# A change to a kernel

A Trainium2 kernel in Tile. Each change is traced through the code before it is run; then its result is given, and at the end why.

## The inputs

From the reference program:

~~~python
D_MODEL = 1024
BATCH = 1
SEQ = 1024
DEPTH = 2
GRID_W = 64
CTX_LEN = 256
D_FF = 4 * D_MODEL
EPS = 1e-6
N_EVEN = (DEPTH + 1) // 2
N_ODD = DEPTH // 2
MLSTM_HEADS = 6
MLSTM_DH = 128
D_A = MLSTM_HEADS * MLSTM_DH
D_B = D_MODEL - D_A
FNET_GROUPS = 4
FNET_GC = D_B // FNET_GROUPS
MLSTM_CHUNK = 64
QK_CONV_W = 3
EVEN_IN = 4 * D_A + 4 * MLSTM_HEADS + D_B
DIFF_HEADS = 6
DIFF_DH = 64
DIFF_DV = 2 * DIFF_DH
D_C = DIFF_HEADS * DIFF_DV
D_D = D_MODEL - D_C
CONV_W = 31
ODD_IN = 3 * D_C + 2 * D_D
Q_BLOCK = 128
ROPE_BASE = 10000.0
kernel_name = "hybrid_mlstm_fnet_diffattn_conformer_dit"
_first_inputs = setup_inputs
_narrow_inputs = setup_inputs
~~~

The reference program's inputs, by name, type and shape:

~~~text
x: float32 [1, 1024, 1024]
c: float32 [1, 1024]
ctx: float32 [1, 256, 1024]
c_ctx: float32 [1024]
w_mod: float32 [2, 1024, 6144]
b_mod: float32 [2, 6144]
g_norm: float32 [2, 2, 1024]
w_in_even: float32 [1, 1024, 3352]
b_gate: float32 [1, 24]
w_qk_conv: float32 [1, 3, 1536]
g_mlstm_head: float32 [1, 768]
w_out_even: float32 [1, 1024, 1024]
w_in_odd: float32 [1, 1024, 2816]
lam_p: float32 [1, 4, 64]
g_subln: float32 [1, 128]
w_dw: float32 [1, 31, 256]
g_conv_ln: float32 [1, 256]
b_conv_ln: float32 [1, 256]
w_out_odd: float32 [1, 1024, 1024]
w_ff1: float32 [2, 1024, 4096]
w_ff2: float32 [2, 4096, 1024]
g_final: float32 [1024]
~~~

## The kernel

This version passes the check below. Parts that the changes do not touch are left out, as marked.

~~~python
import math
from contextlib import ExitStack, nullcontext
import numpy as np
import concourse.bass as bass
from concourse import mybir
from concourse.masks import make_identity
F32 = mybir.dt.float32
F32R = mybir.dt.float32r
AF = mybir.ActivationFunctionType
ALU = mybir.AluOpType
PSUM = bass.MemoryType.PSUM
DRAM = bass.MemoryType.DRAM
ADD, SUB, MUL, MAX, MIN = ALU.add, ALU.subtract, ALU.mult, ALU.max, ALU.min
P = 128
D = 1024
KT = D // P
T_LAT, T_CTX = 1024, 256
NTOK = T_LAT + T_CTX
NCH = NTOK // P
EPS = 1e-6
TBS = [(0, 512), (512, 512), (1024, 256)]
HB = 3
OUT1 = (6, 7, 0, 1, 2, 3, 4, 5)
# ... lines 24 to 29 stand in the diff
def body(tc, A, out):
    with ExitStack() as es:
        trunk(tc, es, A, out)
def flat(t):
    return t.rearrange("p a b c -> p (a b c)")
def trunk(tc, es, A, out):
    nc = tc.nc
    act, dve, pool, pe, sp = nc.scalar, nc.vector, nc.gpsimd, nc.tensor, nc.sync
    cst = es.enter_context(tc.tile_pool(name="cst", bufs=1))
    wp = es.enter_context(tc.tile_pool(name="wp", bufs=1))
    ap_ = es.enter_context(tc.tile_pool(name="acts", bufs=1))
    psa = es.enter_context(tc.tile_pool(name="psa", bufs=3, space=PSUM))
    psb_stack = es.enter_context(ExitStack())
    cur = {"psb": psb_stack.enter_context(tc.tile_pool(name="psb", bufs=4, space=PSUM))}
    dram = es.enter_context(tc.tile_pool(name="dram", bufs=1, space=DRAM))
    def f(ap):
        return ap.bitcast(F32)
    ident = cst.tile([P, P], F32, name="ident")
    make_identity(nc, ident)
    ones = cst.tile([P, P], F32, name="ones")
    nc.any.memset(ones, 1.0)
    oneD = cst.tile([P, 1], F32, name="oneD")
    nc.any.memset(oneD, 1.0 / D)
    vec = cst.tile([P, NVEC], F32, name="vec")
    sp.dma_start(vec, A["vec"])
    def col(i):
        return vec[:, i:i + 1]
    def acc(w=512):
        t = psa.tile([P, 512], F32, tag="acc", name="acc")
        return t[:, :w]
    def aux(name="aux"):
        return cur["psb"].tile([P, 512], F32, tag="aux", name=name)
    def lone():
        return cur["psb"].tile([P, 512], F32, tag="lone", bufs=1, name="lone")
    def wstage(src, shape):
        st = wp.tile([P, 1024], F32, tag="st", bufs=3, name="st")
        n = int(np.prod(shape))
        v = st[:, :n]
        if len(shape) == 2:
            v = v.rearrange("p (a b) -> p a b", b=shape[1])
        sp.dma_start(v, src)
        return v
    nsplit = [0]
    def wsplit(v, shape, pl=None, tag="wa", bufs=3):
        pl = pl or wp
        n = int(np.prod(shape))
        hi = pl.tile([P, 1024], F32R, tag=tag + "h", bufs=bufs, name=tag + "h")[:, :n]
        lo = pl.tile([P, 1024], F32R, tag=tag + "l", bufs=bufs, name=tag + "l")[:, :n]
        if len(shape) == 2:
            hi = hi.rearrange("p (a b) -> p a b", b=shape[1])
            lo = lo.rearrange("p (a b) -> p a b", b=shape[1])
        act.copy(hi, v)
        dve.tensor_sub(lo, v, f(hi))
        return hi, lo
    def wload(src, shape, pl=None, tag="wa", bufs=3):
        return wsplit(wstage(src, shape), shape, pl, tag, bufs)
    def actpair(tb, pl=None, pre="a", bufs=(32, 8)):
        pl = pl or ap_
        if tb == 2:
            t = pl.tile([P, 512], F32R, tag=pre + "2", bufs=bufs[1], name=pre + "2")
            return t[:, :256], t[:, 256:]
        t = pre + "5"
        hi = pl.tile([P, 512], F32R, tag=t, bufs=bufs[0], name=t)
        lo = pl.tile([P, 512], F32R, tag=t, bufs=bufs[0], name=t)
        return hi, lo
    def mm3(ps, lhs, rhs, first, last):
        (lh, ll), (rh, rl) = lhs, rhs
        pe.matmul(ps, lh, rh, start=first, stop=False)
        pe.matmul(ps, lh, rl, start=False, stop=False)
        pe.matmul(ps, ll, rh, start=False, stop=last)
    def strm(tb):
        return 1 if tb == 2 else 0
    def proj(ps, w, h, order=range(KT)):
# ... lines 103 to 113 left out
    def mod_half(l, ch, h, st_fn, bank):
        ps = bank()
        for k in range(KT):
            v = st_fn(A["w_mod"][l, k, :, ch, h * 512:(h + 1) * 512]).rearrange("p (t j i) -> p t j i", j=4, i=32)
# ... lines 118 to 128 left out
    def mod_steps_dve(l, ch, ns, load, nk):
        b0 = V_BM + (l * 6 + ch) * 8
        for q in range(4):
            sc = cst.tile([P, 512], F32, tag="dg", name="sc")
            av = [cst.tile([P, 256], F32, tag="mt", name="av"), sc[:, 0:256]]
            for k0 in range(0, KT, nk):
                w = load(A["w_mod"][l, k0:k0 + nk, :, ch, q * 256:(q + 1) * 256].rearrange("k p c -> p k c"), (nk, 256))
                for k in range(k0, k0 + nk):
# ... lines 137 to 141 left out
                    yield
# ... lines 143 to 152 left out
            yield
# ... lines 154 to 158 left out
    def sq_acc(tmp, x, k, tot):
        w = x.shape[-1]
        if k == 0:
            act.activation(tot[:, :w], x, AF.Square)
        else:
            s = tmp()
            act.activation(s[:, :w], x, AF.Square)
# ... lines 166 to 168 left out
    def rstd_steps(tot, w, scale_col, aux=aux):
# ... lines 170 to 180 left out
        yield
        pe.matmul(pr[:, :w], ones, dg[:, :n, :], start=True, stop=True)
        yield pr
    def rstd_of(*a):
        *_, pr = rstd_steps(*a)
        return pr
    later = []
    def norm_later(tot, w, bank, sink):
        def steps():
            yield 3
            st = rstd_steps(tot, w, oneD, bank)
            next(st)
            yield 5
            sink(next(st))
        g = steps()
        later.append([next(g), g])
    def passed(us):
        for e in list(later):
            e[0] -= us
            if e[0] <= 0:
                e[0] = next(e[1], None)
                if e[0] is None:
                    later.remove(e)
    def drain():
        while later:
            passed(100)
    def norm_apply(tmp, x, r, l, n, k, s, tb):
        w = x.shape[-1]
# ... lines 209 to 211 left out
        hi, lo = actpair(tb)
        act.activation(hi, t, AF.Identity, bias=b)
        dve.scalar_tensor_tensor(lo, t, b, f(hi), ADD, SUB)
        return hi, lo
    hT = {}
    eg = ExitStack()
    pf4 = eg.enter_context(tc.tile_pool(name="four", bufs=1, side="right", reuse_waits="tile"))
    bg = pf4.tile([P, 24], F32, name="bg")
    sp.dma_start(bg, A["b_gate"].partition_broadcast(P))
    with tc.tile_pool(name="start", bufs=1) as p0, tc.tile_pool(name="startw", bufs=1) as p0w:
        xs = {(k, tb): p0.tile([P, TBS[tb][1]], F32, name=f"x{k}_{tb}") for tb in (0, 1, 2) for k in range(KT)}
        def tmp():
            return p0.tile([P, 512], F32, tag="tmp", bufs=8, name="tmp")
        def st0(src):
            t = p0w.tile([P, 512], F32, tag="wm", bufs=8, name="wm")
            sp.dma_start(t, src)
            return t
        def load_xs(tb):
            o, w = TBS[tb]
            for k in range(KT):
                sp.dma_start(xs[k, tb], A["xT"][:, k, o:o + w])
# ... lines 233 to 243 left out
        for h in (0, 1):
            mod_half(0, 1, h, st0, aux)
            for a, b in ((0, 3), (3, 6), (6, 8))[2 * h:2 * h + 2]:
                wgf.append(wload(A["w_gf"][:, a:b, :], (b - a, 280)))
# ... lines 248 to 250 left out
        for tb in (1, 2):
            load_xs(tb)
        for tb in (1, 2):
            apply0(tb, rstd0(tb), range(KT))
    rb = dram.tile([3, NCH, 2, 2, 2, P], F32, name="rb")
    dc = dram.tile([12, NCH], F32, name="dc")
    hraw = dram.tile([6, P, NTOK], F32, name="hraw")
    og = dram.tile([6, P, NTOK], F32, name="og")
    yf = dram.tile([2, P, NTOK], F32, name="yf")
# ... lines 260 to 266 left out
        tb, off = (c // 4, c % 4 * P) if c < 8 else (2, (c - 8) * P)
        return tb, off
    QS = P ** -0.5
    with ExitStack() as em, eg:
# ... lines 271 to 274 left out
        sp.dma_start(chd, A["chd"])
# ... lines 276 to 278 left out
        for c, ks in [(c, (0, 1, 2, 3)) for c in range(3)] + [(c, (4, 5, 6, 7)) for c in range(3)] + \
                [(c, range(KT)) for c in range(3, NCH)]:
            tb, off = tok(c)
            if c not in gps:
                gps[c] = acc(280)
            ps = gps[c]
            for k in ks:
                w = wgf[k // 3]
                mm3(ps, tuple(t[:, off:off + P] for t in hT[k, tb]), (w[0][:, k % 3, :], w[1][:, k % 3, :]),
# ... lines 288 to 290 left out
            with tc.high_priority():
                dve.tensor_add(G[:, c, :], ps[:, 0:24], bg)
                act.copy(fh[:, c, :], ps[:, 24:280])
# ... lines 294 to 365 left out
        def to_rb(kind, t):
            for d in range(2):
                for g in range(3):
                    a = 32 * d + 2 * g
                    sp.dma_start(rb[g, :, kind, d].rearrange("c h t -> h c t"), ch(t)[a:a + 2])
        for d in range(2):
            sp.dma_start(dc[6 * d:6 * d + 6, :], dcy[32 * d:32 * d + 6, :])
        sp.dma_start(decb, dc.partition_broadcast(P))
# ... lines 374 to 384 left out
        def qk_tile(dst, h, hh, wcol):
            w = wload(A["w_qk0"][wcol], (KT, P))
# ... lines 387 to 389 left out
            for tb, (o, n) in enumerate(TBS):
                ps = acc(n)
                proj(ps, w, [hT[k, tb] for k in range(KT)])
                b = 1 + o if tb < 2 else 3 + o
                act.copy(u[:, b:b + n], ps)
# ... lines 395 to 414 left out
        zl = [aux("zl") for _ in range(4)]
        for k in range(8):
            th_, tl_ = wload(A["tabl"][k], (1024,))
# ... lines 418 to 421 left out
        def chan(zs, W, o0):
            n = W // 2
            for m in range(2):
                z0, y1 = (pm.tile([P, 512], F32, tag="ct", bufs=2, name="ct") for _ in range(2))
                z1, y0 = (pm.tile([P, 512], F32, tag="cy", bufs=2, name="cy") for _ in range(2))
                act.copy(z0[:, 0:n], zs[m][0])
                act.copy(z1[:, 0:n], zs[m][1])
# ... lines 429 to 432 left out
                act.copy(z0[:, 0:n], pp[:, :n])
# ... lines 434 to 437 left out
                sp.dma_start(yf[m, :, o0:o0 + n], y0[:, :n])
                sp.dma_start(yf[m, :, o0 + n:o0 + W], y1[:, :n])
        chan([zl[0:2], zl[2:4]], T_LAT, 0)
        th_, tl_ = wload(A["tabc"], (2, 256))
        zc = [aux("zc") for _ in range(2)]
# ... lines 443 to 449 left out
        def v_proj0(g):
            v = {}
            wv = [wload(A["w_v0"][g][:, a:a + 4, :], (4, 256)) for a in (0, 4)]
            for c in (9, 8, 7, 6, 5, 4, 3, 2, 1, 0):
                tb, off = tok(c)
                ps = acc(256)
                for kk in range(KT):
                    w = wv[kk // 4]
                    mm3(ps, tuple(t[:, off:off + P] for t in hT[kk, tb]),
# ... lines 459 to 461 left out
                act.copy(v[c][:, :, 0:P], ps.rearrange("p (h d) -> p h d", d=P))
# ... lines 463 to 465 left out
        def stm(src, shape):
            t = pb.tile([P, 1, 256], F32, tag="stm", bufs=3, name="stm")
            sp.dma_start(t, src)
            return t
        def all_mods():
            for l, c in ((0, 2), (0, 4), (0, 3), (0, 5)):
                yield from mod_steps_dve(l, c, 2, stm, 1)
        mods = all_mods()
        def mods_on(n):
            with tc.high_priority(offset=-400):
                for _ in range(n):
                    next(mods, None)
        def st_update(g, c, d, k, v, old):
# ... lines 479 to 490 left out
            if old is None:
                act.copy(new, pv3(pu))
# ... lines 493 to 498 left out
        def mlstm(g, q, k, v):
            order_b = (9, 8, 7, 6, 5, 4, 3, 2, 1, 0)
            order_f = (8, 9, 0, 1, 2, 3, 4, 5, 6, 7)
            cb, st = {}, None
            for c in order_b:
                cb[c] = st
                if c != 0:
                    st = st_update(g, c, 1, k, v, st)
                    mods_on(2)
            cf = None
            for c in order_f:
                tb, off = tok(c)
                bc = pb.tile([P, 2, 2, 2, P], F32, tag="bc", bufs=2, name="bc")
                sp.dma_start(bc, rb[g, c].partition_broadcast(P))
# ... lines 513 to 527 left out
                for d in range(2):
# ... lines 529 to 539 left out
                    pn.append(ps)
# ... lines 541 to 550 left out
                for hh in range(2):
# ... lines 552 to 554 left out
                    act.activation(jk, ht[:, hh, :], AF.Square, accum_out=ss[:, hh:hh + 1])
# ... lines 556 to 566 left out
                sp.dma_start(hraw[2 * g:2 * g + 2, :, c * P:(c + 1) * P].rearrange("h p t -> p h t"), ho)
        def o_tile(w, h, tb):
            o, n = TBS[tb]
            ps = acc(n)
# ... lines 571 to 583 left out
        for h in range(3):
            w = wload(A["w_o0"][h], (KT, P))
            for tb in (0, 1, 2):
                o_tile(w, h, tb)
        wo = [wload(A["w_o0"][h], (KT, P)) for h in (3, 4, 5)]
        for tb in (0, 1, 2):
            for h in (3, 4, 5):
                o_tile(wo[h - 3], h, tb)
    class Res:
        def __init__(self, l, tmp):
            self.l, self.tmp, self.x, self.tot, self.bank = l, tmp, {}, {}, lone
        def update(self, ps, ch, fo, tb, norm, seg=None):
# ... lines 596 to 598 left out
            with tc.high_priority():
                dve.scalar_tensor_tensor(xt, ps, mod[:, self.l, ch, fo, s:s + 1], xt, MUL, ADD)
            if norm:
# ... lines 602 to 604 left out
                with tc.high_priority() if seg else nullcontext():
                    sq_acc(self.tmp, xt, fo, self.tot[key])
        def out_mm(self, w, cat, fo, tb, order):
            ps = acc(TBS[tb][1])
            proj(ps, w, [cat[k, tb] for k in range(KT)], order)
            self.update(ps, 2, fo, tb, True)
            passed(TBS[tb][1] / 100)
        def norm2(self, tb, h2):
# ... lines 613 to 615 left out
            norm_later(self.tot[tb], TBS[tb][1], self.bank, sink)
    def mlp(res, pf, pw, p2, tbs, h2, segs, finish, pre, lead, side):
        l = res.l
        nh = A["ff1"].shape[1]
        first = nh % HB or HB
        blocks = [list(range(first))] + [list(range(b, b + HB)) for b in range(first, nh, HB)]
        def load(hd, w1, w2):
            if hd not in w1:
                w1[hd] = wload(A["ff1"][l, hd], (KT, P))
            if hd not in w2:
                w2[hd] = wload(A["ff2"][l, hd], (1024,), pw, "wb")
        def up(w1, tb):
            n = TBS[tb][1]
            ps = acc(n)
            proj(ps, w1, [h2[k, tb] for k in range(KT)])
            r = pf.tile([P, 512], F32, tag="s5", bufs=13, name="s5")[:, :n]
            act.activation(r, ps, AF.Relu)
            act.activation(r, r, AF.Square)
            hi, lo = actpair(tb, p2 if tb == 2 else pf, "s", (13, 3))
            act.copy(hi, r)
            dve.tensor_sub(lo, r, f(hi))
            passed(n / 100)
            return hi, lo
        def down(blk, w2, s, fo, seg, norm):
            tb, a, n = seg
            ps = aux("ff2")[:, :n]
            for j, hd in enumerate(blk):
                mm3(ps, tuple(t[:, fo * P:(fo + 1) * P] for t in w2[hd]), tuple(t[:, a:a + n] for t in s[hd, tb]),
                    j == 0, j == len(blk) - 1)
            res.update(ps, 5, fo, tb, norm, seg if norm else None)
            passed(len(blk) * n / 800)
        def ups(blk, w1, w2, s, tb):
            for hd in blk:
                load(hd, w1, w2)
                s[hd, tb] = up(w1[hd], tb)
        torder = list(dict.fromkeys(g[0] for g in segs))
        w1, w2, s = {}, {}, {}
        for i, tb in enumerate(torder):
            for bi, blk in enumerate(blocks[:lead]):
                if lead > 1:
# ... lines 656 to 658 left out
                ups(blk, w1, w2, s, tb)
                if bi == 0 and i + 1 < len(torder) and pre:
                    pre[torder[i + 1]]()
                for fo in range(KT):
                    down(blk, w2, s, fo, (tb, 0, TBS[tb][1]), False)
        for blk in blocks[lead:-1]:
            w1, w2, s = {}, {}, {}
            for hd in blk:
                load(hd, w1, w2)
                for tb in tbs:
                    s[hd, tb] = up(w1[hd], tb)
            for fo in range(KT):
                for _ in range(3):
                    next(side, None)
                for tb in tbs:
                    down(blk, w2, s, fo, (tb, 0, TBS[tb][1]), False)
        for _ in side:
            pass
        blk = blocks[-1]
        w1, w2, s = {}, {}, {}
        two = len(torder) == 2
        ups(blk, w1, w2, s, torder[0])
        for i, tb in enumerate(torder):
            if i + 1 < len(torder):
                ups(blk[:1] if two else blk, w1, w2, s, torder[i + 1])
            elif two:
                ups(blk[1:], w1, w2, s, tb)
            for seg in segs:
                if seg[0] == tb:
                    for fo in range(KT):
                        down(blk, w2, s, fo, seg, True)
                    norm_later(res.tot[seg], seg[2], acc if two and seg == segs[-1] else lone,
                               lambda r, seg=seg: finish(seg, r))
        drain()
    def split_act(t, tb):
        hi, lo = actpair(tb)
        act.copy(hi, t)
        dve.tensor_sub(lo, t, f(hi))
        return hi, lo
    xd = dram.tile([P, KT, T_LAT], F32, name="xd")
    h1 = {}
    with ExitStack() as ef:
        pfw, pfx, pf, pfy = (ef.enter_context(tc.tile_pool(name=n, bufs=1, reuse_waits="tile"))
                             for n in ("ffw0", "ffx0", "ff0", "ffy0"))
        def tmp():
            return pf.tile([P, 512], F32, tag="s5", bufs=13, name="s5")
        def cat0(k, tb):
            o, w = TBS[tb]
            a = tmp()[:, :w]
            if k < 6:
                b = tmp()[:, :w]
                sp.dma_start(a, hraw[k, :, o:o + w])
                sp.dma_start(b, og[k, :, o:o + w])
                dve.scalar_tensor_tensor(a, b, 1.0, a, ADD, MUL)
            else:
                sp.dma_start(a, yf[k - 6, :, o:o + w])
# ... lines 715 to 718 left out
        ws = [wload(A["w_out0"][fo], (KT, P)) for fo in range(2)]
        for tb in (0, 1, 2):
            for k in order:
                cat[k, tb] = cat0(k, tb)
        for tb in (0, 1, 2):
# ... lines 724 to 727 left out
        for fo in range(5):
            w = ws[fo] if fo < 2 else wload(A["w_out0"][fo], (KT, P))
            for tb in (0, 1, 2):
                o, n = TBS[tb]
                for k in range(fo * 2, min(8, fo * 2 + 2)):
                    sp.dma_start(res.x[k, tb], A["xT"][:, k, o:o + n])
                res.out_mm(w, cat, fo, tb, order)
        wl = [wload(A["w_out0"][fo], (KT, P), pfw, "wb") for fo in range(5, 8)]
        h2 = {}
        for tb in (0, 2, 1):
# ... lines 738 to 740 left out
        def fin0(seg, r):
            tb, o, w = seg[0], *TBS[seg[0]]
            for k in range(KT):
                if tb < 2:
                    sp.dma_start(xd[:, k, o:o + w], res.x[k, tb])
                h1[k, tb] = norm_apply(tmp, res.x[k, tb], r, 1, 0, k, strm(tb), tb)
        def mods1():
            for c in (1, 0, 2, 4, 3, 5):
                yield from mod_steps_dve(1, c, 2 if c < 2 else 1, wstage, 4)
            mod_affine(1, 0)
            mod_affine(1, 1, 1)
        mlp(res, pf, pfw, pfy, (0, 1, 2), h2, [(tb, 0, TBS[tb][1]) for tb in (0, 2, 1)], fin0, None, 1,
            mods1())
    lam_init = 0.8 - 0.6 * math.exp(-0.3 * 1)
    ha = dram.tile([6, P, T_LAT], F32, name="ha")
    yd = dram.tile([2, P, T_LAT], F32, name="yd")
    qd = dram.tile([3, 4, 2, 2, 32, T_LAT], F32R, name="qd")
    kd = dram.tile([3, 4, 2, 2, 32, NTOK], F32R, name="kd")
# ... lines 759 to 761 left out
    pc = er.enter_context(tc.tile_pool(name="proj1", bufs=1, side="right", reuse_waits="tile"))
    psb_stack.close()
    psb2 = e1.enter_context(tc.tile_pool(name="psb2", bufs=2, space=PSUM, reuse_waits="tile"))
    cur["psb"] = psb2
    pss = e1.enter_context(tc.tile_pool(name="pss", bufs=3, space=PSUM, reuse_waits="tile"))
# ... lines 767 to 775 left out
    sp.dma_start(lp, A["lam_p"].partition_broadcast(P))
# ... lines 777 to 780 left out
    dve.tensor_reduce(ls, lq, mybir.AxisListType.X, ADD)
# ... lines 782 to 788 left out
    def glu(m):
        wg = wload(A["w_glu"][2 + m], (KT, P))
        wa = wload(A["w_glu"][m], (KT, P))
# ... lines 792 to 794 left out
        for tb in (0, 1):
            o = TBS[tb][0]
            pg_, pa_ = acc(), acc()
# ... lines 798 to 800 left out
            proj(pa_, wa, hk(tb))
            dve.scalar_tensor_tensor(u[:, 15 + o:15 + o + 512], t, 1.0, pa_, ADD, MUL)
        return u
    def conv(m, u):
# ... lines 805 to 808 left out
        z.append(zm)
    def layernorm_silu(tb):
        o = TBS[tb][0]
        pmn = acc()
# ... lines 813 to 816 left out
        for m in range(2):
            dve.tensor_sub(z[m][:, o:o + 512], z[m][:, o:o + 512], pmn)
            act.activation(tq if m else zt, z[m][:, o:o + 512], AF.Square)
        dve.tensor_add(zt, zt, tq)
        yield
        st = rstd_steps(zt, 512, one256[:, 0:1], acc)
        next(st)
        yield
        r = next(st)
        for m in range(2):
# ... lines 827 to 832 left out
            sp.dma_start(yd[m, :, o:o + 512], v)
        yield
    def to_stack(dst, g, half, t, o, n, sc):
        hi = pc.tile([P, 512], F32R, tag="rh", bufs=2, name="rh")[:, :n]
        lo = pc.tile([P, 512], F32R, tag="rh", bufs=2, name="rh")[:, :n]
        act.activation(hi, t, AF.Copy, scale=sc)
        dve.scalar_tensor_tensor(lo, t, sc, f(hi), MUL, SUB)
        for kind, s in ((0, hi), (1, lo)):
            sp.dma_start(f(dst[g, :, kind, half, :, o:o + n]), f(s))
    def rope_proj(g, q):
        w = [wload(A["w_qk1"][q, g, half], (KT, P)) for half in range(2)]
        dst, sc = (kd, 1.0) if q else (qd, 0.125)
        for tb in ((0, 1, 2) if q else (0, 1)):
            o, n = TBS[tb]
            pA, pB = acc(n), acc(n)
            proj(pA, w[0], hk(tb))
            proj(pB, w[1], hk(tb))
            t = [pc.tile([P, 512], F32, tag="rt", bufs=3, name="rt")[:, :n] for _ in range(3 if tb < 2 else 2)]
            if tb == 2:
                act.copy(t[0], pA)
                act.copy(t[1], pB)
                to_stack(dst, g, 0, t[0], o, n, sc)
                to_stack(dst, g, 1, t[1], o, n, sc)
                yield
                continue
            c_, s_ = (pc.tile([P, 512], F32, tag=x, bufs=1, name=x) for x in ("rc", "rs"))
            sp.dma_start(c_, A["rope"][0, :, o:o + n])
            sp.dma_start(s_, A["rope"][1, :, o:o + n])
            dve.tensor_mul(t[0], pA, c_)
            dve.tensor_mul(t[1], pB, s_)
            dve.tensor_sub(t[2], t[0], t[1])
            dve.tensor_mul(t[0], pA, s_)
# ... lines 865 to 868 left out
            yield
    def v_proj(g):
        wv = [wload(A["w_v1"][g][:, a:a + 4, :], (4, 256)) for a in (0, 4)]
        v = {}
        for c in (0, 1, 2, 3, 8, 9, 4, 5, 6, 7):
            tb, off = tok(c)
            ps = acc(256)
            for kk in range(KT):
                w = wv[kk // 4]
                mm3(ps, tuple(t[:, off:off + P] for t in h1[kk, tb]),
                    (w[0][:, kk % 4, :], w[1][:, kk % 4, :]), kk == 0, kk == KT - 1)
            vt = pv.tile([P, 256], F32, tag="v", bufs=13, name="v")
            act.copy(vt, ps)
# ... lines 882 to 884 left out
    AX = mybir.AxisListType.X
    def attention(g, v, tb_major):
        K, Q = {}, {}
        its = [(0, 0), (1, 0), (1, 1), (0, 1)] if tb_major else [(hh, tb) for hh in (0, 1) for tb in (0, 1)]
        for hh, tb in its:
            o = TBS[tb][0]
            for m in range(2):
                if (hh, m) not in K:
                    K.pop((1 - hh, m), None)
                    K[hh, m] = pm.tile([P, NTOK], F32R, tag="K", bufs=3, name="K")
                    sp.dma_start(f(K[hh, m]), f(kd[g, 2 * hh + m].rearrange("a b i t -> (a b i) t")))
                Q[m] = pm.tile([P, 2, 512], F32R, tag="Q", bufs=3, name="Q")
                for kind in range(2):
                    src = qd[g, 2 * hh + m, kind].rearrange("b i t -> (b i) t")[:, o:o + 512]
                    for dup in range(2):
                        sp.dma_start(f(Q[m][64 * dup:64 * dup + 64, kind, :]), f(src))
            for qb in range(4):
                p = []
                Z = pt.tile([P, 2, 3], F32, tag="Z", bufs=3, name="Z")
                for m in range(2):
                    S, mx = [], pt.tile([P, 3], F32, tag="mx", bufs=3, name="mx")
                    for i, (a, n) in enumerate(SEG):
                        s_ = pss.tile([P, 512], F32, tag="S", name="S")[:, :n]
                        for kind in range(2):
                            pe.matmul(s_, Q[m][:, kind, qb * P:(qb + 1) * P], K[hh, m][:, a:a + n],
                                      start=(kind == 0), stop=(kind == 1))
                        dve.tensor_reduce(mx[:, i:i + 1], s_, AX, MAX)
                        S.append(s_)
# ... lines 913 to 915 left out
                    for i, (a, n) in enumerate(SEG):
                        act.activation(e[:, a:a + n], S[i], AF.Exp, bias=nm, accum_out=Z[:, m, i:i + 1])
                    p.append(e)
                zs = pt.tile([P, 4], F32, tag="zs", bufs=3, name="zs")
                dve.tensor_reduce(zs[:, 0:2], Z, AX, ADD)
# ... lines 921 to 925 left out
                for c0 in (0, 4, 8):
# ... lines 927 to 929 left out
                        pe.transpose(pT[:, (c - c0) * P:(c - c0 + 1) * P], p[0][:, c * P:(c + 1) * P], ident)
                    aT = pt.tile([P, 512], F32, tag="aT", bufs=3, name="aT")
                    act.copy(aT[:, :n * P], pT[:, :n * P])
                    po = aux("po") if po is None else po
                    for c in range(c0, c0 + n):
                        pe.matmul(po[:, 0:P], aT[:, (c - c0) * P:(c - c0 + 1) * P], v[c][:, hh * P:(hh + 1) * P],
                                  start=(c == 0), stop=(c == NCH - 1))
                ob = pt.tile([P, P], F32, tag="ob", bufs=2, name="ob")
                ss = pt.tile([P, 2], F32, tag="ss", bufs=2, name="ss")
                act.activation(ob, po[:, 0:P], AF.Square, scale=zs[:, 2:3], accum_out=ss[:, 0:1])
                dve.tensor_scalar(ss[:, 0:1], ss[:, 0:1], 1.0 / P, EPS, MUL, ADD)
                pool.tensor_tensor(ss[:, 1:2], ss[:, 0:1], nhalf[:, 0:1], ALU.pow)
                dve.tensor_mul(ss[:, 1:2], ss[:, 1:2], zs[:, 2:3])
                act.activation(ob, po[:, 0:P], AF.Copy, scale=ss[:, 1:2])
                pe.transpose(po[:, P:2 * P], ob, ident)
                oo = pt.tile([P, P], F32, tag="oo", bufs=2, name="oo")
                act.activation(oo, po[:, P:2 * P], AF.Copy, scale=gsl)
                t0 = o + qb * P
                sp.dma_start(ha[2 * g + hh, :, t0:t0 + P], oo)
                yield
    pt = e1.enter_context(tc.tile_pool(name="att", bufs=1, reuse_waits="tile"))
    def qk_proj1(g):
        for q in (1, 0):
            for _ in rope_proj(g, q):
                pass
    v = v_proj(0)
    u = [glu(0)]
    qk_proj1(0)
    conv(0, u[0])
    for _ in attention(0, v, False):
        pass
    u.append(glu(1))
    qk_proj1(1)
    v = v_proj(1)
    conv(1, u[1])
    for _ in attention(1, v, False):
        pass
    parts = {"K": rope_proj(2, 1), "Q": rope_proj(2, 0), "0": layernorm_silu(0), "1": layernorm_silu(1)}
    for c in "KK0K0Q01Q11":
        next(parts[c])
    v = v_proj(2)
    er.close()
    def cat1(k, tb):
        o, w = TBS[tb]
        a = wp.tile([P, 1024], F32, tag="st", bufs=3, name="st")[:, :w]
        sp.dma_start(a, (ha[k] if k < 6 else yd[k - 6])[:, o:o + w])
        return split_act(a, tb)
    px = es.enter_context(tc.tile_pool(name="x0", bufs=1, side="right", reuse_waits="tile"))
    res = Res(1, lambda: px.tile([P, 512], F32, tag="t", bufs=5, name="t"))
    cat, h2 = {}, {}
    def load_x(pl, tb, t, dt, src):
        o, w = TBS[tb]
# ... lines 982 to 989 stand in the diff
        res.update(ps, 2, fo, tb, b == KT)
        passed((b - a) * TBS[tb][1] / 800)
    def load_cat(tb, ks):
        for k in ks:
            cat[k, tb] = cat1(k, tb)
    res.bank = acc
    load_x(px, 0, "x", F32, xd)
    load_cat(0, OUT1[:6])
    for n, _ in enumerate(attention(2, v, True)):
        if n < 8:
            out_part(n, 0, 0, 6)
        elif n < 11:
            out_part(n - 8, 1, 0, 6)
        elif n < 15:
            for fo in (2 * n - 22, 2 * n - 21):
                out_part(fo, 0, 6, KT)
        if n == 3:
            load_cat(1, OUT1[:6])
            load_x(ap_, 1, "a2", F32R, xd)
# ... lines 1009 to 1015 stand in the diff
    def spill(k, tb):
        sp.dma_start(x2[:, k, tb * 512:tb * 512 + 512], res.x[k, tb])
    def osplit(pl, tag, bufs, v, b=None):
        hi, lo = (pl.tile([P, 512], F32R, tag=tag, bufs=bufs, name=tag) for _ in range(2))
        if b is None:
            act.copy(hi, v)
            dve.tensor_sub(lo, v, f(hi))
        else:
            act.activation(hi, v, AF.Identity, bias=b)
            dve.scalar_tensor_tensor(lo, v, b, f(hi), ADD, SUB)
        return hi, lo
    def scaled(k, tb, r):
        t = res.x[k, tb]
        dve.scalar_tensor_tensor(t, t, AB[:, 3, k, 0:1], r, MUL, MUL)
        return t
    def shift(k):
        return mod[:, 1, 3, k, 0:1]
    def right0(r):
        for op, k0 in (("1", 0), ("2", HK)):
            B[op] = [osplit(ap_, "a5", 32, scaled(k, 0, r), shift(k)) for k in range(k0, k0 + HK)]
    def right1(r):
        x, d = res.x, {}
        for k in range(HK):
            scaled(k, 1, r)
            dve.tensor_sub(x[k, 0], x[k, 1], x[k, 0])
# ... lines 1041 to 1050 stand in the diff
        B["7"] = [osplit(po_, "o", 20, x[k, 1], db[:, k:k + 1]) for k in range(HK)]
# ... lines 1052 to 1093 stand in the diff
            return t[n]
        def keep(n):
            return lambda ps: act.copy(e(n), ps)
        def square(n):
            dve.scalar_tensor_tensor(t[n], t[n], 0.0, t[n], MAX, MUL)
# ... lines 1099 to 1111 stand in the diff
                for n in ("11", "12", "21", "22"):
                    sp.dma_start(sd[2 * (j - NWP) + int(n[0]) - 1, int(n[1]) - 1], t[n])
                return
            def new(a, b):
                v = px.tile([P, 512], F32, tag="t", bufs=5, name="t")
                dve.tensor_sub(v, a, b)
                return v
            o = {"1": t["11"], "2": t["21"], "3": t["22"]}
            o["5"] = new(t["12"], t["11"])
            o["6"] = new(t["22"], o["5"])
            dve.tensor_sub(t["12"], t["22"], t["12"])
# ... lines 1123 to 1129 stand in the diff
        nb = {}
# ... lines 1131 to 1139 stand in the diff
            def g(ps):
# ... lines 1141 to 1151 stand in the diff
    for fo in range(3, KT):
        out_part(fo, 1, 0, 6)
    e1.close()
    psb3 = es.enter_context(tc.tile_pool(name="psb3", bufs=1, space=PSUM, reuse_waits="tile"))
# ... lines 1156 to 1176 stand in the diff
    lead[2].store()
    for j in range(3, 16):
        u = up_unit(j)
        u.run(*WORDER)
        u.store()
    load_x(px, 0, "x", F32, x2)
# ... lines 1183 to 1193 stand in the diff
            s4[hd, tb] = osplit(*((ap_, "a5", 32) if tb else (po_, "o", 20)), v)
    def fin1(seg, r):
        tb, a, n = seg
        o = TBS[tb][0] + a
        for k in range(KT):
            t = res.x[k, tb][:, a:a + n]
            dve.scalar_tensor_tensor(t, t, col(V_GF + k), r[:, :n], MUL, MUL)
            sp.dma_start(out[:, k, o:o + n], t)
    segs = [(0, 0, 512), (1, 0, 256), (1, 256, 256)]
# ... lines 1203 to 1209 stand in the diff
            res.update(ps, 5, fo, tb, True, seg)
            passed(4 * n / 800)
        norm_later(res.tot[seg], n, acc if seg == segs[-1] else lone, lambda r, seg=seg: fin1(seg, r))
    drain()
def fourier_tables():
    def pos(T):
        t, k = np.arange(T)[:, None], np.arange(T // 2)[None, :]
        ang = 2 * np.pi * ((t * k) % T) / T
        c, s = np.cos(ang), np.sin(ang)
        s[:, 0] = 1.0 - 2.0 * (np.arange(T) % 2)
        return (np.concatenate([c, s], axis=1) / np.sqrt(T)).astype(np.float32)
    j = np.arange(64)
    ang = 2 * np.pi * (np.outer(j, j) % 64) / 64
    chd = np.zeros((P, 2, P), np.float32)
    for q, m in enumerate((np.cos(ang), np.sin(ang))):
        chd[0:64, q, 0:64] = chd[64:, q, 64:] = (m / 8.0).astype(np.float32)
    return pos(T_LAT).reshape(8, P, 1024), pos(T_CTX).reshape(2, P, 256).transpose(1, 0, 2), chd
def rope_tables():
    t = np.arange(T_LAT)
    inv = np.float32(10000.0) ** (-np.arange(16, dtype=np.float32) / np.float32(16))
    ang = np.concatenate([(t // 64).astype(np.float32)[:, None] * inv, (t % 64).astype(np.float32)[:, None] * inv], 1)
    ang = np.tile(ang.T, (4, 1))
    return np.stack([np.cos(ang), np.sin(ang)]).astype(np.float32)
def layout(inputs):
    i = {k: np.asarray(v) for k, v in inputs.items()}
    a = {}
    x = np.concatenate([i["x"][0], i["ctx"][0]], axis=0)
    a["xT"] = x.T.reshape(KT, P, NTOK).transpose(1, 0, 2)
    cols = [i["c"][0], i["c_ctx"], i["g_norm"], i["b_mod"], i["w_qk_conv"][0], i["g_mlstm_head"][0],
            i["g_subln"][0], i["w_dw"][0], i["g_conv_ln"][0], i["b_conv_ln"][0], i["g_final"]]
    a["vec"] = np.concatenate([v.reshape(-1, P) for v in cols], axis=0).T
    we = i["w_in_even"][0]
    def cols128(w):
        return w.reshape(KT, P, -1, P).transpose(2, 1, 0, 3)
    a["w_qk0"] = cols128(we[:, 0:1536])
    a["w_v0"] = we[:, 1536:2304].reshape(KT, P, 3, 256).transpose(2, 1, 0, 3)
    a["w_o0"] = cols128(we[:, 2304:3072])
    a["w_gf"] = we[:, 3072:3352].reshape(KT, P, 280).transpose(1, 0, 2)
    a["b_gate"] = i["b_gate"][0]
    a["tabl"], a["tabc"], a["chd"] = fourier_tables()
    a["w_out0"] = cols128(i["w_out_even"][0])
    a["w_out1"] = cols128(i["w_out_odd"][0])[:, :, OUT1, :]
    wo = i["w_in_odd"][0]
    a["w_glu"] = cols128(wo[:, 2304:2816])
    a["w_v1"] = wo[:, 1536:2304].reshape(KT, P, 3, 256).transpose(2, 1, 0, 3)
    a["w_qk1"] = wo[:, 0:1536].reshape(KT, P, 2, 3, 4, 2, 32).transpose(2, 3, 5, 1, 0, 4, 6)
# ... lines 1256 to 1266 stand in the diff
    import concourse.bacc as bacc
    import concourse.tile as tile
    from concourse.bass_utils import run_bass_kernel_spmd
    nc = bacc.Bacc("TRN2", target_bir_lowering=False, num_devices=1, dynamic_dma_scratch_size=1024)
    arrays, A = {}, {}
    for n, v in layout(inputs).items():
        arrays[f"in_{n}_dram"] = v
        A[n] = nc.dram_tensor(f"in_{n}_dram", v.shape, mybir.dt.from_np(v.dtype), kind="ExternalInput").ap()
    out = nc.dram_tensor("out_0_dram", (P, KT, T_LAT), F32, kind="ExternalOutput").ap()
    with tile.TileContext(nc) as tc:
        body(tc, A, out)
    r = run_bass_kernel_spmd(nc, [arrays], core_ids=[0])
    o = np.asarray(r.results[0]["out_0_dram"])
    return np.ascontiguousarray(o.transpose(2, 1, 0).reshape(1, T_LAT, D))
~~~

## The check

Each version is built for the chip and then run in the instruction-level simulator with its race detector on. The run must end, and the outputs must be finite and agree with the reference within bounds. A version can fail by a data race, a semaphore race, a deadlock, NaN or inf, wrong values, a read of memory that it has not written, or a refusal by the build. The simulator fills memory that was never written with NaN and refuses most reads of bytes that still belong to an earlier tile. Tile gives a tile its slot at its first write; tiles of one tag take their slots in the order in which the code first writes them, while other ready work may be reordered; a deadlock over slots is found when the kernel is built.

## Change 1, to the kernel above

~~~diff
--- before.py
+++ after.py
@@ -24,6 +24,7 @@
 DBLK = ((0, 1, 2), (3, 4, 5), (6, 7, 8), (9, 10, 11), (12, 13))
 NWP = 14
 WORDER = ("1", "5", "6", "3", "7", "2", "4")
+NSPLIT = 5
 V_C, V_CC, V_GN, V_BM, V_CONV, V_GH, V_GS, V_DW, V_LNG, V_LNB, V_GF = (
     0, 8, 16, 48, 144, 180, 186, 187, 249, 251, 253)
 NVEC = 261
@@ -982,8 +983,8 @@
         for k in range(KT):
             res.x[k, tb] = f(pl.tile([P, w], dt, tag=t, bufs=8, name=t))
             sp.dma_start(res.x[k, tb], src[:, k, o:o + w])
-    def out_part(fo, tb, a, b):
-        w = wload(A["w_out1"][fo][:, a:b, :], (b - a, P))
+    def out_part(fo, tb, a, b, pl=None, tag="wa"):
+        w = wload(A["w_out1"][fo][:, a:b, :], (b - a, P), pl, tag)
         ps = acc(TBS[tb][1])
         for j in range(a, b):
             mm3(ps, (w[0][:, j - a, :], w[1][:, j - a, :]), cat[OUT1[j], tb], j == a, j == b - 1)
@@ -1009,7 +1010,7 @@
         elif n == 10:
             load_cat(0, OUT1[6:])
     x2 = dram.tile([P, KT, T_LAT], F32, name="x2")
-    sw = dram.tile([NWP, 7, P, 512], F32, name="sw")
+    sw = dram.tile([NWP, 7, 2, P, 512], F32R, name="sw")
     sd = dram.tile([4, 2, P, 512], F32, name="sd")
     HK = KT // 2
     B = {}
@@ -1041,10 +1042,10 @@
         B["5"] = [osplit(ap_, "a5", 32, x[k, 0]) for k in range(HK)]
         for k in range(HK):
             scaled(k + HK, 1, r)
-            pool.tensor_sub(x[k, 0], x[k + HK, 1], x[k, 0])
+            dve.tensor_sub(x[k, 0], x[k + HK, 1], x[k, 0])
         B["6"] = [osplit(po_, "o", 20, x[k, 0], shift(k + HK)) for k in range(HK)]
         B["3"] = [osplit(ap_, "a5", 32, x[k + HK, 1], shift(k + HK)) for k in range(HK)]
-        db = pf.tile([P, HK], F32, name="db")
+        db = pf.tile([P, 16], F32, name="db")[:, 0:HK]
         dve.tensor_sub(db, mod[:, 1, 3, HK:KT, 0], mod[:, 1, 3, 0:HK, 0])
         for k in range(HK):
             pool.tensor_sub(x[k, 1], x[k + HK, 1], x[k, 1])
@@ -1052,42 +1053,84 @@
         for k in range(HK):
             pool.tensor_sub(x[k + HK, 0], x[k + HK, 0], x[k, 0])
         B["4"] = [osplit(ap_, "a2", 8, x[k + HK, 0]) for k in range(HK)]
-    def left(s0, s1, m):
-        f0, f1 = (wp.tile([P, 1024], F32, tag="st", bufs=3, name="st")[:, :2 * m] for _ in range(2))
-        for t, s_ in ((f0, s0), (f1, s1)):
-            sp.dma_start(t, s_)
-        y = pf.tile([P, 1024], F32, tag="ws", bufs=1, name="ws")[:, :2 * m]
-        X = wsplit(f0, (2 * m,))
-        pool.tensor_add(y[:, :m], f1[:, :m], f1[:, m:])
-        pool.tensor_sub(y[:, m:], y[:, :m], f0[:, :m])
-        Y = wsplit(y, (2 * m,), pfw, "wb")
-        pool.tensor_sub(f1[:, :m], f0[:, :m], f1[:, :m])
-        pool.tensor_sub(f0[:, m:], f0[:, m:], y[:, m:])
-        V = wsplit(f0[:, m:], (m,), pfw, "wb")
-        Z = wsplit(f1, (2 * m,))
-        at = {"1": (X, 0), "2": (X, m), "5": (Y, 0), "6": (Y, m), "3": (V, 0), "7": (Z, 0), "4": (Z, m)}
-        return {op: tuple(t[:, a:a + m] for t in w) for op, (w, a) in at.items()}
-    def product(ps, op, Aop, Bop, first):
+    def left(load, n, eng, again=False):
+        def four(t):
+            return t[:, :2 * n * P].rearrange("p (e n c) -> p e n c", e=2, c=P)
+        def split(v, pl, tag):
+            e = v.shape[1]
+            hi, lo = (four(pl.tile([P, 1024], F32R, tag=tag + x, bufs=3, name=tag + x))[:, 0:e] for x in "hl")
+            act.copy(hi, v)
+            dve.tensor_sub(lo, v, f(hi))
+            return [(hi[:, i], lo[:, i]) for i in range(e)]
+        def raw(i):
+            t = four(wp.tile([P, 1024], F32, tag="st", bufs=3, name="st"))
+            load(i, t)
+            return t
+        ops = {}
+        f0 = raw(0)
+        ops["1"], ops["2"] = split(f0, wp, "wa")
+        yield ops
+        if again:
+            f0 = raw(0)
+        f1, y = raw(1), four(pf.tile([P, 1024], F32, tag="ws", bufs=1, name="ws"))
+        eng.tensor_add(y[:, 0], f1[:, 0], f1[:, 1])
+        eng.tensor_sub(y[:, 1], y[:, 0], f0[:, 0])
+        ops["5"], ops["6"] = split(y, pfw, "wb")
+        eng.tensor_sub(f1[:, 0], f0[:, 0], f1[:, 0])
+        eng.tensor_sub(f0[:, 1], f0[:, 1], y[:, 1])
+        ops["3"], = split(f0[:, 1:2], pfw, "wb")
+        ops["7"], ops["4"] = split(f1, wp, "wa")
+        yield ops
+    def up_left(j, again):
+        def load(i, t):
+            sp.dma_start(t, A["ff1"][1, 2 * j + i].rearrange("p (e n) c -> p e n c", e=2))
+        return left(load, HK, pool, again)
+    def down_left(blk, fo):
+        n, h = len(blk), 2 * blk[0]
+        def load(i, t):
+            for e in range(2):
+                sp.dma_start(t[:, e], A["ff2"][1, h + e:h + 2 * n:2, :, (fo + i) * P:(fo + i + 1) * P].rearrange(
+                    "h p c -> p h c"))
+        return left(load, n, dve)
+    def product(ps, op, Aop, Bop, first, js=None):
         n = len(Bop[op])
-        for j in range(n):
-            (lh, ll), (rh, rl) = (t[:, j * P:(j + 1) * P] for t in Aop[op]), Bop[op][j]
+        for j in js or range(n):
+            (lh, ll), (rh, rl) = (t[:, j] for t in Aop[op]), Bop[op][j]
             for i, (l_, r_) in enumerate(((lh, rh), (lh, rl), (ll, rh))):
                 pe.matmul(ps, l_, r_, start=bool(first) and j == 0 and i == 0, stop=j == n - 1 and i == 2,
                           skip_group_check=True)
-        passed(0.68 * n)
+        passed(0.68 * len(js or range(n)))
     BANK = {"1": ("a", 1), "6": ("a", 0), "7": ("a", 0), "4": ("a", 0), "5": ("b", 1), "3": ("b", 0), "2": ("d", 1)}
     class Unit:
-        def __init__(self, Aop, done):
-            self.A, self.done, self.ps = Aop, done, {}
+        def __init__(self, left, done):
+            self.left, self.done, self.ps = left, done, {}
+            self.A = next(left)
+        def bank(self, op):
+            b, first = BANK[op]
+            if first:
+                self.ps[b] = acc() if b == "a" else cur["psb"].tile([P, 512], F32, tag="bd", bufs=4, name="bd")
+            return self.ps[b], first
+        def finish(self, op, ps):
+            with tc.high_priority():
+                self.done[op](ps)
         def run(self, *ops):
             for op in ops:
-                bank, first = BANK[op]
-                if first:
-                    self.ps[bank] = acc() if bank == "a" else cur["psb"].tile([P, 512], F32, tag=bank, bufs=2, name=bank)
-                product(self.ps[bank], op, self.A, B, first)
-                with tc.high_priority():
-                    self.done[op](self.ps[bank])
-    def up_unit(j):
+                if op not in self.A:
+                    next(self.left)
+                ps, first = self.bank(op)
+                product(ps, op, self.A, B, first)
+                self.finish(op, ps)
+    def together(units, op):
+        for u in units:
+            if op not in u.A:
+                next(u.left)
+        banks = [u.bank(op) for u in units]
+        for j in range(HK):
+            for u, (ps, first) in zip(units, banks):
+                product(ps, op, u.A, B, first, (j,))
+        for u, (ps, _) in zip(units, banks):
+            u.finish(op, ps)
+    def up_unit(j, again=False):
         t = {}
         def e(n):
             t[n] = f(px.tile([P, 512], F32, tag="x", bufs=8, name="x"))
@@ -1099,13 +1142,17 @@
         def plus(n):
             def g(ps):
                 dve.tensor_add(t[n], t[n], ps)
-                square(n)
+                if n == "11":
+                    act.activation(t[n], t[n], AF.Relu)
+                    act.activation(t[n], t[n], AF.Square)
+                else:
+                    square(n)
             return g
         def last(ps):
             act.activation(e("21"), ps, AF.Relu)
         done = {"1": keep("11"), "5": keep("22"), "6": keep("12"), "3": plus("12"), "7": plus("22"), "2": plus("11"),
                 "4": last}
-        u = Unit(left(*(A["ff1"][1, 2 * j + i].rearrange("p a b -> p (a b)") for i in range(2)), 512), done)
+        u = Unit(up_left(j, again), done)
         def store():
             act.activation(t["21"], t["21"], AF.Square)
             if j >= NWP:
@@ -1123,7 +1170,13 @@
             o["7"] = t["12"]
             o["4"] = new(t["21"], o["6"])
             for i, op in enumerate(WORDER):
-                sp.dma_start(sw[j, i], o[op])
+                v = o[op]
+                if i < NSPLIT:
+                    hi = po_.tile([P, 512], F32R, tag="o", bufs=20, name="o")
+                    act.copy(hi, v)
+                    sp.dma_start(f(sw[j, i, 0]), f(hi))
+                    dve.tensor_sub(v, v, f(hi))
+                sp.dma_start(f(sw[j, i, 1]), v)
         u.store = store
         return u
     def down_ops(blk):
@@ -1131,9 +1184,16 @@
         for i, op in enumerate(WORDER):
             nb[op] = []
             for j in blk:
-                v = px.tile([P, 512], F32, tag="t", bufs=5, name="t")
-                sp.dma_start(v, sw[j, i])
-                nb[op].append(osplit(*((ap_, "a5", 32) if i < 4 else (po_, "o", 20)), v))
+                at = (ap_, "a5", 32) if i < 4 else (po_, "o", 20)
+                if i < NSPLIT:
+                    w = tuple(at[0].tile([P, 512], F32R, tag=at[1], bufs=at[2], name=at[1]) for _ in range(2))
+                    for e in range(2):
+                        sp.dma_start(f(w[e]), f(sw[j, i, e]))
+                else:
+                    v = px.tile([P, 512], F32, tag="t", bufs=5, name="t")
+                    sp.dma_start(v, f(sw[j, i, 1]))
+                    w = osplit(*at, v)
+                nb[op].append(w)
         return nb
     def down_unit(blk, fo):
         def upd(*to):
@@ -1141,11 +1201,10 @@
                 for k, tb in to:
                     dve.scalar_tensor_tensor(res.x[k, tb], ps, mod[:, 1, 5, k, 0:1], res.x[k, tb], MUL, ADD)
             return g
-        n, o = len(blk), 2 * blk[0] * P
-        h = fo + HK
+        h = fo + 1
         done = {"1": upd((fo, 0)), "6": upd((fo, 1)), "7": upd((h, 1)), "4": upd((h, 0)), "5": upd((h, 1)),
                 "3": upd((fo, 1)), "2": upd((fo, 0))}
-        return Unit(left(*(A["ff2w"][k, :, o:o + 2 * n * P] for k in (fo, h)), n * P), done)
+        return Unit(down_left(blk, fo), done)
     for k in range(KT):
         spill(k, 0)
     norm_later(res.tot[0], 512, res.bank, right0)
@@ -1156,21 +1215,20 @@
     cur["psb"] = psb3
     res.bank = lone
     pfw, pf, po_ = (es.enter_context(tc.tile_pool(name=n, bufs=1, reuse_waits="tile")) for n in ("ffw1", "ff1", "ffo"))
-    lead = [up_unit(j) for j in range(1)]
+    lead = [up_unit(0, True)]
     drain()
     lead[0].run("1", "2")
     load_cat(1, OUT1[6:])
     for fo in range(KT):
-        out_part(fo, 1, 6, KT)
+        out_part(fo, 1, 6, KT, pfw, "wb")
         spill(fo, 1)
     norm_later(res.tot[1], 512, res.bank, right1)
     for j in (1, 2):
-        lead.append(up_unit(j))
+        lead.append(up_unit(j, True))
         lead[j].run("1", "2")
     drain()
     for op in "56374":
-        for u in lead[:2]:
-            u.run(op)
+        together(lead[:2], op)
     for u in lead[:2]:
         u.store()
     lead[2].run(*"56374")
@@ -1183,11 +1241,11 @@
     load_x(ap_, 1, "a2", F32R, x2)
     for blk in DBLK:
         B = down_ops(blk)
-        for fo in range(HK):
+        for fo in range(0, KT, 2):
             down_unit(blk, fo).run(*WORDER)
     s4, w4 = {}, []
     for hd in range(4):
-        w4.append(wload(A["ff2s"][hd], (1024,), *((None, "wa") if hd % 2 else (pfw, "wb"))))
+        w4.append(wload(A["ff2"][1, 2 * NWP + hd], (1024,), *((None, "wa") if hd % 2 else (pfw, "wb"))))
         for tb in (0, 1):
             v = px.tile([P, 512], F32, tag="t", bufs=5, name="t")
             sp.dma_start(v, sd[hd, tb])
@@ -1203,7 +1261,7 @@
     for seg in segs:
         tb, a, n = seg
         for fo in range(KT):
-            ps = cur["psb"].tile([P, 512], F32, tag="bd"[fo % 2], bufs=2, name="ps")[:, :n]
+            ps = cur["psb"].tile([P, 512], F32, tag="bd", bufs=4, name="ps")[:, :n]
             for hd in range(4):
                 mm3(ps, tuple(t[:, fo * P:(fo + 1) * P] for t in w4[hd]), tuple(t[:, a:a + n] for t in s4[hd, tb]),
                     hd == 0, hd == 3)
@@ -1256,11 +1314,7 @@
     a["lam_p"] = i["lam_p"][0]
     a["rope"] = rope_tables()
     a["ff1"] = np.stack([cols128(i["w_ff1"][l]) for l in range(2)])
-    f2 = i["w_ff2"].reshape(2, -1, P, D)
-    a["ff2"] = f2[:1]
-    hd = [2 * j + e for b in DBLK for e in range(2) for j in b]
-    a["ff2w"] = f2[1, hd].reshape(len(hd), P, KT, P).transpose(2, 1, 0, 3).reshape(KT, P, -1)
-    a["ff2s"] = f2[1, 2 * NWP:]
+    a["ff2"] = i["w_ff2"].reshape(2, -1, P, D)
     a["w_mod"] = i["w_mod"].reshape(2, KT, P, 6, D)
     return {k: np.ascontiguousarray(v) for k, v in a.items()}
 def kernel(**inputs):
~~~

### Trace

1. The hunks, in order.
   - `NSPLIT = 5` is new.
   - `out_part` gains `pl, tag`, so its weights may sit in `pfw` under "wb".
   - DRAM tile `sw` becomes `[NWP, 7, 2, P, 512]` F32R.
   - In `right1` one subtract moves from `pool` to `dve`, and `db` becomes 16 wide and is sliced to 4.
   - `left` becomes a generator in two parts, with 4-D views of "st", "wa", "wb", "ws". `up_left` and `down_left` feed it.
   - `product` gains `js`. `Unit` pulls the generator lazily. PSUM tags "b" and "d" merge into "bd" with 4 bufs. `together` is new.
   - `plus("11")` squares on ACT.
   - `store` writes hi and lo for `i < 5`, with hi in tag "o".
   - `down_ops` reads those halves straight into F32R tiles.
   - `down_unit` pairs `fo, fo+1`. Inputs `ff2w` and `ff2s` go, and `ff2` holds both layers.

2. Layout of the weights. `A["ff1"][1, 2 * j + i]` is [128, 8, 128]. `"p (e n) c -> p e n c"` with e=2 gives [128, 2, 4, 128], and `four` with n=4 views all 1024 columns the same way. For ff2, n=3 views 768 columns and n=2 views 512. Block (12,13) has h=24: `24:28:2` gives 24, 26 and `25:28:2` gives 25, 27. These are heads 2j+e, e outer and j inner, as the old `hd` list had them. Each source is [128, n, 128] after the rearrange, matching `t[:, e]`. The layer-1 tail is `2 * NWP + hd` = 28..31, each [128, 1024], as `wload(..., (1024,))` needs. Layer 0 still reads `A["ff2"][l, hd]` with l=0. Nothing printed still names `ff2w` or `ff2s`.

3. Algebra of `left`. Old: X = f0; y0 = f1a+f1b; y1 = y0−f0a; f1a ← f0a−f1a; f0b ← f0b−y1; "3" = f0b, "7" = f1a, "4" = f1b. The new lines give the same values. Op "2" must use the old f0b: `split(f0, wp, "wa")` precedes the change of `f0[:, 1]`, and the write after that read is tracked on the tile. With `again`, `f0 = raw(0)` reloads before use. The split of `f0[:, 1:2]` has e=1, so hi is [128,1,n,128] and `ops["3"],` unpacks one pair. `t[:, j]` is [128,128], a legal stationary operand.

4. Output columns. `fo` runs 0, 2, 4, 6 with `h = fo + 1`; `load(i)` takes columns `(fo + i) * P`. Left half 0 updates `res.x[fo, ...]` and half 1 updates `res.x[fo+1, ...]`. All eight k are covered once per block, so the changed pairing agrees with `upd`.

5. Lazy generator against the "st" slots (3). Does a parked f0 starve other stages? The leads, parked across `load_cat` and `out_part`, all use `True`, so their first f0 is dead after the split. For j ≥ 3, f0 waits only across op "1", then f1 follows; two of three slots are used. The down units are the same.

6. `together` and "wb" (3 slots). For op "5" both generators run first: u0 takes wb(5,6) and wb(3), u1 takes wb(5,6), and u1's wb(3) is the fourth. It waits for u0's (5,6), read last by op "6" of u0. Op "6" needs wb(5,6) of u0 and u1 only, both already placed. "ws" has one buffer: u1's y waits for u0's y, whose readers are u0's splits and subtracts. u1's f1 waits for an st of u0, whose last readers are the splits of "3" and "7,4"; these need wb slot 2 and a wa slot, freed once the leads' ops "1","2" are done. No edge comes back from u1(3). The question of a cycle closes, since other ready ACT work may pass the waiting copy.

7. PSUM. psa 3 + lone 1 + bd 4 = 8 banks. The leads hold three "a" banks; `out_part` runs while only lead 0 holds one. The three "2" products take bd 1–3. Their readers, `plus("11")`, wait for "x" slots that `right1` frees; `right1` uses lone, so it depends on none of them. Then u0's "5" takes bd 4 and u1's takes a slot freed by `plus("11")`. Final segments use "bd" after all units.

8. Accumulation in `together`. j runs 0..3 with units alternating, each in its own bank. `start` is true only for first, j==0, i==0; `(j,)` is truthy even for j=0, so `js or range(n)` takes it. Op "6" continues bank "a" without start after "1". The PSUM page of the Trainium skill says a `first_mm` clears only its own bank and quadrants, and here the interleaved groups sit in different banks. `finish` comes after all of an op's matmuls.

9. "x" (8 slots). First writes: 11 of u0, u1, u2; 22 and 12 of u0, u1; 21 of u0; then 21 of u1 as the ninth. It waits for u0's `store` to release a tile. That store needs only u0's four tiles, "t" and "o". Its text comes after `together(..., "4")`, but there is no data edge from u1's 21. No cycle.

10. "o" (20 slots). B["6"] and B["7"] hold 4 pairs each, 16 tiles, leaving 4. Each store with `j < NWP` writes five hi tiles, one per op with `i < NSPLIT`, and each is freed by its DMA and subtract. The fifth waits only for the first. Afterwards `down_ops` takes 3×3×2=18 in "o" and 4×3×2=24 of 32 in "a5".

11. `store` in place. `dve.tensor_sub(v, v, f(hi))` destroys v. Does another o entry still need it? o holds t11, t21, t22, t12 and three `new` tiles, seven distinct ones, and all differences are formed before the loop. "t" has 5 slots for three. Closed.

12. Names and bytes of `sw`. For i<5 both e=0 and e=1 are written and read; for i=5,6 only `[.., 1]` is written, and `f(sw[j, i, 1])` is all that is read. No NaN reaches a tile. For i<5 lo is kept as fp32, not rounded to F32R, before entering an F32R tile; lo is already a residual, so the lost bits are far below hi. A DMA through `f()` into F32R tiles is also how `K` and `Q` are filled, though their source was rounded. A builder check that followed rounding through DRAM would be needed to refuse this; the Trainium skill does not say there is one.

13. Small items. `db` grows by 48 bytes, and `db[:, k:k + 1]` reads only the four written columns. The `dve` subtract in `right1` has legal SBUF operands. Relu then Square equals max(t,0)·t. `out_part` with "wb" runs after `pfw` is made, and every "wb" tile is [P,1024]. `hi` reuses existing slots, so no other SBUF grows.

14. Weighing. No step led to a failure. The riskiest new access is the read of `sw[j, i, e]` into F32R tiles; it closes on `sp.dma_start(f(sw[j, i, 0]), f(hi))` and the `[.., 1]` store beside it. What remains is slot pressure in `together`, which closes on op "6" not needing u1's wb(3), plus acceptance of the strided slice and the unrounded lo. The version is expected to pass.

Verdict before the run: it passes the check (chance of passing: 82 in 100).

### Result

The version passed the check. It also gave the right result on a Trainium2 chip.

## Why change 1 passed

A near version deadlocked:

~~~text
DeadlockException: Deadlock detected!
Tile st_23253 (needed by I-23254, InstDMACopy from kernel.py::1084) is waiting for a slot of tag 'st' (without tag= or offset=, a tile's tag is its name) of pool 'wp' (bufs=3); all of that tag's slots are held by st_22866, st_23058, st_23109.
Tile a2_25690 (needed by I-25691, InstDMACopy from kernel.py::985) is waiting for a slot of tag 'a2' (without tag= or offset=, a tile's tag is its name) of pool 'acts' (bufs=8); all of that tag's slots are held by a2_23234, a2_23235, a2_23238, a2_23239, a2_23242, a2_23243, a2_23246, a2_23247.
[cut]
~~~

From that version to this one:

~~~diff
--- before.py
+++ after.py
@@ -1054,5 +1054,5 @@
             pool.tensor_sub(x[k + HK, 0], x[k + HK, 0], x[k, 0])
         B["4"] = [osplit(ap_, "a2", 8, x[k + HK, 0]) for k in range(HK)]
-    def left(load, n, eng):
+    def left(load, n, eng, again=False):
         def four(t):
             return t[:, :2 * n * P].rearrange("p (e n c) -> p e n c", e=2, c=P)
@@ -1071,4 +1071,6 @@
         ops["1"], ops["2"] = split(f0, wp, "wa")
         yield ops
+        if again:
+            f0 = raw(0)
         f1, y = raw(1), four(pf.tile([P, 1024], F32, tag="ws", bufs=1, name="ws"))
         eng.tensor_add(y[:, 0], f1[:, 0], f1[:, 1])
@@ -1080,8 +1082,8 @@
         ops["7"], ops["4"] = split(f1, wp, "wa")
         yield ops
-    def up_left(j):
+    def up_left(j, again):
         def load(i, t):
             sp.dma_start(t, A["ff1"][1, 2 * j + i].rearrange("p (e n) c -> p e n c", e=2))
-        return left(load, HK, pool)
+        return left(load, HK, pool, again)
     def down_left(blk, fo):
         n, h = len(blk), 2 * blk[0]
@@ -1129,5 +1131,5 @@
         for u, (ps, _) in zip(units, banks):
             u.finish(op, ps)
-    def up_unit(j):
+    def up_unit(j, again=False):
         t = {}
         def e(n):
@@ -1151,5 +1153,5 @@
         done = {"1": keep("11"), "5": keep("22"), "6": keep("12"), "3": plus("12"), "7": plus("22"), "2": plus("11"),
                 "4": last}
-        u = Unit(up_left(j), done)
+        u = Unit(up_left(j, again), done)
         def store():
             act.activation(t["21"], t["21"], AF.Square)
@@ -1214,5 +1216,5 @@
     res.bank = lone
     pfw, pf, po_ = (es.enter_context(tc.tile_pool(name=n, bufs=1, reuse_waits="tile")) for n in ("ffw1", "ff1", "ffo"))
-    lead = [up_unit(j) for j in range(1)]
+    lead = [up_unit(0, True)]
     drain()
     lead[0].run("1", "2")
@@ -1223,5 +1225,5 @@
     norm_later(res.tot[1], 512, res.bank, right1)
     for j in (1, 2):
-        lead.append(up_unit(j))
+        lead.append(up_unit(j, True))
         lead[j].run("1", "2")
     drain()
~~~

The tightest place is tag 'st' of pool `wp`, with three slots. `lead` holds three units, and each is stopped at the first `yield ops` after ops "1" and "2" have been split from `f0`. The generator later needs `f0` again, for `eng.tensor_sub(y[:, 1], y[:, 0], f0[:, 0])`. Without a reload, each stopped unit keeps its 'st' tile.

In the near version three such tiles fill the tag. The message shows st_23253 waiting at the `load` of `up_left`, with st_22866, st_23058 and st_23109 holding every slot. These are likely the three leads' `f0` and a lead's `raw(1)`; the message does not name them. The a2_25690 wait is likely downstream: eight 'a2' tiles match the four pairs of `B["4"]`, which op "4" must still read before `load_x` can reuse them.

The cure is `if again:` `f0 = raw(0)`, with `up_unit(0, True)` and `up_unit(j, True)`: the first tile ends at its split, and a second load serves the rest. The rule, three slots and no release before the last reader, comes from the code and the message. Before the change, `left` used up `f0` and `f1` in one go, so no unit stopped between its two loads.

The near version gave no program.

The trace in hindsight. Step 5 decided it: the leads "all use `True`, so their first f0 is dead after the split", which is what the near version lacks.

One slip there: "The leads, parked across `load_cat` and `out_part`". Only lead 0 is; leads 1 and 2 are made after that loop, and are parked until `together`, or until `lead[2].run`. The finding does not depend on it.

The recounts hold: nine first writes of "x" (3+2+2+2), 18 tiles in "o", 24 in "a5", eight banks.

Step 12 left open whether the builder refuses an unrounded `lo` copied into an F32R tile. It did not, and the chip's result was right. Step 6 left the one "ws" buffer and the fourth "wb" tile to reordering; the build found no cycle.

To carry over. When a change turns a producer into a generator that stops half-way, count the tiles each stopped instance will still read, times the instances stopped at once, against that tag's `bufs`, and leave a slot for the next load.
